# A change to a kernel

A Trainium2 kernel in raw Bass. Each change is traced through the code before it is run; then its result is given, and at the end why.

## The inputs

From the reference program:

~~~python
D_MODEL = 1024
BATCH = 1
SEQ = 256
DEPTH = 1
HEAD_DIM = 64
GRID_W = 64
NA_HEADS = 8
NA_KH_MAX = 8
NA_KW = 16
NA_QCB = NA_KW
NA_SPAN = 2 * NA_KW
SW_HEADS = 8
SW_KV_HEADS = 2
SW_WINDOW = 128
SW_BLOCK = 128
T5_BUCKETS = 32
T5_MAX_DIST = 128
FFN_HIDDEN = -(-8 * D_MODEL // (3 * 256)) * 256
A_W = NA_HEADS * HEAD_DIM
B_QW = SW_HEADS * HEAD_DIM
B_KVW = SW_KV_HEADS * HEAD_DIM
IN_WIDTHS = [A_W, A_W, A_W, B_QW, B_KVW, B_KVW, D_MODEL, D_MODEL]
IN_WIDTH = sum(IN_WIDTHS)
IN_SPLITS = list(np.cumsum(IN_WIDTHS)[:-1])
RMS_EPS = 1e-6
NEG_INF = -1e30
CHUNK = 64
MIX_WIDTH = D_MODEL
RET_WIDTH = MIX_WIDTH // 2
RWKV_WIDTH = MIX_WIDTH - RET_WIDTH
RET_HEADS = 4
RET_HEAD_DIM = RET_WIDTH // RET_HEADS
RWKV_HEAD_DIM = 64
RWKV_HEADS = RWKV_WIDTH // RWKV_HEAD_DIM
DECAY_LORA = 64
AAA_LORA = 64
GATE_LORA = 128
RWKV_COLS = 3 * RWKV_WIDTH + DECAY_LORA + AAA_LORA + GATE_LORA
IN_COLS = 4 * RET_WIDTH + RWKV_COLS
N_GROUPS = 4
EXPERTS_PER_GROUP = 8
TOP_K = 2
def setup_inputs(seed=0):
    out = dict(first_inputs(seed))
    for name, value in second_inputs(seed + 1).items():
        if name != "x":
            out[name + "_2"] = value
    return out
def setup_inputs(seed=0):
    import zlib
    import numpy as np
    out = dict(_drawn_inputs(seed))
    spreads = {}
    factors = {'q_norm_a': 3.502,
     'k_norm_a': 3.23,
     'q_norm_b': 4.144,
     'k_norm_b': 4.974,
     'sink_b': 6.514,
     't5_table': 3.097,
     'ret_gn_gain_2': 3.738,
     'rwkv_k_k_2': 3.939,
     'rwkv_gn_gain_2': 7.001,
     'norm2_gain_2': 2.877,
     'b_route_group_2': 8.0,
     'b_route_expert_2': 3.577,
     'final_norm_gain_2': 2.852}
    for name, (base, spread) in spreads.items():
        noise = np.random.default_rng([zlib.crc32(name.encode()), seed]).standard_normal(out[name].shape)
        drawn = base * np.exp(spread * noise) if base else spread * noise
        out[name] = __import__('jax').numpy.asarray(drawn.astype(out[name].dtype))
    for name, factor in factors.items():
        out[name] = (out[name] * factor).astype(out[name].dtype)
    return out
~~~

## The kernel

This version passes the check below. Parts that the changes do not touch are left out, as marked.

~~~python
from contextlib import ExitStack
import numpy as np
import concourse.bass as bass
from concourse import mybir
F32 = mybir.dt.float32
F32R = mybir.dt.float32r
I32 = mybir.dt.int32
ALU = mybir.AluOpType
ACT = mybir.ActivationFunctionType
AX = mybir.AxisListType.X
P = 128
T = 256
NT = T // P
D = 1024
DK = D // P
HD = 64
GRID_W = 64
EPS = 1e-6
NEG = -1e30
A_W = 512
NQKV = 3 * A_W + 512 + 256
FFN = 2816
FFK = FFN // P
REL = 2 * T - 1
EXT = T + P
KW = 16
RET_H, RET_D = 4, 128
RW_H = 8
CH = 64
NCH = T // CH
DECAY = float(np.exp(-0.5))
FTC = 14
E = 32
EG = 4
CAP = 32
NG = E // EG
DE = 512
ROUNDS = T // CAP
QK_SUMS = ((192, 32), (224, 20))
SLOT = 4096
NSLOT = 3
QUAD = 2 * SLOT
NQ = 4
B0 = NSLOT * SLOT
def layout(*fields, base=0):
    at, out = base, {}
    for name, size in fields:
        out[name] = (at, at + size)
        at += size
    out["end"] = at
    return out
# ... lines 52 to 54 left out
LF = layout(("hTh", FFK * T), ("hTl", FFK * T), ("silu", 1024), base=B0)
LM = layout(("M", 14 * 1024), ("fT", FTC * 257), ("RT", 2048), ("gap", 498), ("N", 4096), base=B0)
LE = layout(("G", 256), ("Gw", 256), ("GT", 256), ("sg", 512), ("h", 512), ("hT", 512), base=NQ * QUAD)
ARENA = max(L1["end"], LM["end"], LE["end"])
CHUNK = 2048
def place(lo):
    return (lo, lo + CHUNK // 2)
W_SIG = (place(L1["sig"][0]), place(L1["sig"][0] + CHUNK))
W_QK = place(L1["qaT"][0])
W_NAT = (L1["nat"][0], L1["nat"][0] + NQKV)
W_PROB, W_PROBT, W_SPARE = (place(L1[n][0]) for n in ("prob", "probT", "spare"))
W_RING = tuple(place(SLOT + n * CHUNK) for n in range(2))
W_FFN = place(LF["end"])
assert LM["N"] == (W_PROBT[0], W_SPARE[0] + CHUNK) and L1["prob"][0] >= LF["end"] + 3 * CHUNK
CST = layout(("ident", 128), ("reset", T), ("winm", 64), ("wina", 64), ("slot", CAP), ("desc4", 4), ("desc32", 32),
# ... lines 70 to 72 left out
COLS = layout(("norm0", 8), ("norm1", 8), ("norm2", 8), ("norm3", 8), ("qa", 1), ("ka", 1), ("qb", 1), ("kb", 1),
              ("mu", FTC), ("w0", 4), ("a0", 4), ("k_k", 4), ("k_a", 4), ("r_k", 4))
ROWS = layout(("sink", 8), ("brt", 36), ("ret_gn", 512), ("rw_gn", 512))
def constants():
    c = np.zeros((P, CST["end"]), np.float32)
    def put(name, a):
        lo, hi = CST[name]
        c[:, lo:hi] = np.asarray(a, np.float32).reshape(P, hi - lo)
# ... lines 81 to 115 left out
def t5_one_hot():
    rel = np.arange(-(T - 1), T)
    half, exact = 16, 8
    n = np.abs(rel)
    large = exact + (np.log(np.maximum(n, 1) / exact) / np.log(128 / exact) * (half - exact)).astype(np.int32)
    bucket = (rel > 0) * half + np.where(n < exact, n, np.minimum(large, half - 1))
    m = np.zeros((33, REL), np.float32)
    m[bucket, np.arange(REL)] = 1.0
    m[32] = np.where(n <= 128, 0.0, NEG)
    return m
def plan_fills():
    f = []
    def add(who, *key):
        f.append((key, who))
    def norm():
        for t in range(NT):
            for b in range(2):
                add("dve", "nt", 0, t, b)
    def turn_qk(*names):
        for s in names:
            for t in range(NT):
                add("act", "qkT", s, t)
# ... lines 138 to 196 left out
    for u in range(3):
        for c in range(2):
            add("act", "p2", u, c)
    for s in ("q", "k"):
        for t in range(NT):
            add("act", "rT", s, t)
    for j in range(3):
        add("dve", "rs", j)
    add("act", "p2", 3, 0)
    for t in range(NT):
        add("dve", "ro", t)
    add("act", "p2", 3, 1)
    for w in ("A", "B", "K", "V"):
        for t in range(NT):
# ... lines 211 to 234 left out
        for t, par in Y_AFTER.get(c, ()):
# ... lines 236 to 252 left out
Y_AFTER = {2: ((0, 0),), 3: ((0, 1), (1, 0), (1, 1))}
RW_ORDER = (6, 2, 3, 0, 1, 4, 5)
INVERSE = (("P2", "act"), ("P2T", "dve"), ("X1", "dve"), ("P4", "act"), ("P4T", "dve"), ("X2", "dve"),
           ("P8T", "act"), ("X3", "dve"), ("T16T", "act"), ("Z1", "act"), ("X4", "dve"), ("T32T", "act"),
           ("Z2", "act"), ("X5", "dve"), ("TT", "act"))
INV_EXTRA = {"X3": ("Aak",), "T32T": ("Arb",), "TT": ("Ark",)}
def build(nc, A, out):
# ... lines 260 to 267 left out
    MB = [b for b in range(8) if b not in last]
    MB += sorted(last)
    with ExitStack() as ctx:
        def sb(name, shape, dt=F32):
            return ctx.enter_context(nc.sbuf_tensor(name, shape, dt))
        def sem(name):
            return ctx.enter_context(nc.semaphore(name))
        def sb_rounded(name, shape):
            offset = -(-nc.sbuf_base // 32) * 32
            whole = sb(name, shape)
            return whole, nc.alloc_sbuf_tensor_at(name + "_rounded", shape, F32R, offset=offset)
# ... lines 279 to 283 left out
        x = sb("x", [P, NT, D])
        xn = sb("xn", [P, NT, D])
        featT, featR = sb_rounded("featT", [P, DK, T])
        featL, featLR = sb_rounded("featL", [P, DK, T])
# ... lines 288 to 297 left out
        psum = ctx.enter_context(nc.psum_tensor("psum", [P, 8, 512], F32))
        def area(lay, name, *shape, of=None):
            lo, hi = lay[name]
            v = (arena if of is None else of)[:, lo:hi]
            if len(shape) == 2:
                v = v.rearrange("p (a b) -> p a b", a=shape[0])
            elif len(shape) == 3:
                v = v.rearrange("p (a b c) -> p a b c", a=shape[0], b=shape[1])
            elif len(shape) == 4:
                v = v.rearrange("p (a b c d) -> p a b c d", a=shape[0], b=shape[1], c=shape[2])
            return v
        def piece(lo, *shape, of=None):
            n = int(np.prod(shape))
            return area({"v": (lo, lo + n)}, "v", *shape, of=of)
        def con(name):
            lo, hi = CST[name]
            return cst[:, lo:hi]
        def colp(name, k=None):
            lo, hi = COLS[name]
            return cols[:, lo:hi] if k is None else cols[:, lo + k:lo + k + 1]
        def row(name):
            lo, hi = ROWS[name]
            return rows[:, lo:hi]
# ... lines 321 to 363 left out
        WT = piece(M0 + 2048 * 2 + 1024, 4, T)
# ... lines 365 to 367 left out
        S = piece(LM["RT"][0], NCH, 4, 64)
        PC = sb("PC", [P, 4, NCH])
# ... lines 370 to 372 left out
        GT = area(LE, "GT", NT, P)
# ... lines 374 to 451 left out
        RPB = rpb.shape[1]
        rpb_copies = nc.dram_tensor("rpb_copies", (8, GRID_W, RPB), F32, kind="Internal").ap()
        t5_copies = nc.dram_tensor("t5_copies", (8, P, REL), F32, kind="Internal").ap()
        def kxn(w, lo, n):
            return w[:, lo:lo + n].rearrange("(k p) n -> p k n", p=P)
        units, uname = [], {}
        def unit(name, *parts):
            uname[name] = len(units)
            units.append(parts)
# ... lines 461 to 478 left out
        for u in range(4):
            unit(("p2", u), (0, DK, 512, kxn(w_in2, 512 * u, 512)))
        for n in range(2):
            unit(("wo2", n), (0, DK, 512, kxn(A["w_out_2"], 512 * n, 512)))
# ... lines 483 to 499 left out
        for u in range(4):
            last_fill[("p2", u)] = ("p2", u, 1)
        last_fill[("down", 5)] = ("down", 1, 1)
        names = list(uname)
        def wview(name, part=0, of=None):
            n = uname[name]
            off, k, w, _ = units[n][part]
            return piece((n % NSLOT) * SLOT + off, k, w, of=of)
        chunks, chunk_of, chunk_last = [], {}, []
        def chunk(name, c, view, hi, last, by):
            chunk_of[name, c] = len(chunks)
            chunks.append((name, view, hi, by))
            chunk_last.append(last)
        def cols256(name, c):
            return lambda of: wview(name, 0, of)[:, :, 256 * c:256 * c + 256]
# ... lines 515 to 541 left out
        for n in range(8):
            chunk(("p2", n // 2), n % 2, cols256(("p2", n // 2), n % 2), ring[(n + len(RW_ORDER)) % 3], ("p2", n // 2, n % 2),
                  "pool")
        for n in range(4):
            chunk(("wo2", n // 2), n % 2, cols256(("wo2", n // 2), n % 2), W_RING[n % 2], ("wo2", n // 2, n % 2), "dve")
        before, lo_level, taken, made = [], [], {}, {"dve": 0, "pool": 0}
# ... lines 548 to 552 left out
        def hi_view(g):
            _, view, hi, _ = chunks[g]
            view, rounded, high = view(arena), view(ring_r), hi_r[hi]
            k, n = view.shape[1], view.shape[2]
            step = hi[1] - hi[0]
            if step == CHUNK // 2:
                return high[:].rearrange("p (k n) -> p k n", k=k), view, rounded
            high = high[:].rearrange("p (a r) -> p a r", a=2)[:, :, 0:CHUNK // 2].rearrange("p a (k n) -> p a k n", n=n)
            return [high] + [w.rearrange("p (a k) n -> p a k n", a=2) for w in (view, rounded)]
        def hi_cols(g, k, lo, n):
            _, view, hi, _ = chunks[g]
            at_ = k * view(arena).shape[2] + lo
            at_ = hi[at_ // (CHUNK // 2)] - hi[0] + at_ % (CHUNK // 2)
            return hi_r[hi][:, at_:at_ + n]
        def lo_cols(g, k, lo, n):
            return chunks[g][1](ring_r)[:, k, lo:lo + n]
        def wait_chunk_read(eng, g):
            if chunk_last[g]:
                wait_filled(eng, *chunk_last[g])
            else:
                name, c = next(key for key, n in chunk_of.items() if n == g)
                eng.wait_ge(down_read, 2 * name[1] + c + 1)
        def wait_split(eng, g):
            eng.wait_ge(lo_ready[chunks[g][3]], lo_level[g])
        def low_part(eng, tensor_tensor, g):
            eng.wait_ge(hi_ready, g + 1)
            high, view, low = hi_view(g)
            tensor_tensor(low, view, high.bitcast(F32), ALU.subtract).then_inc(lo_ready[chunks[g][3]], 1)
        def wait_filled(eng, *key):
            eng.wait_ge(filled, index[key] + 1)
        def wait_emptied(eng, *key):
            eng.wait_ge(emptied[who_of[key]], turn[key] + 1)
        def bank(*key):
            return psum[:, index[key] % 8, :]
        class Steps:
            def __init__(self, eng, s):
                self.eng, self.sem, self.n, self.drains = eng, s, 0, 0
            def link(self, ins):
                ins.then_inc(self.sem, 1)
                self.n += 1
                self.eng.wait_ge(self.sem, self.n)
            def empty(self, who, ins, *key):
                assert who_of[key] == who and turn[key] == self.drains, (key, turn[key], self.drains)
                self.drains += 1
                ins.then_inc(emptied[who], 1)
                self.eng.wait_ge(emptied[who], self.drains)
        PARAMS_IN = 16 * 5
        block = ctx.enter_context(nc.Block())
        moe_w = {"gate": A["w_gate_2"], "up": A["w_up_2"], "down": A["w_down_2"]}
        QUADS_PER_GROUP = 6
        ALLQ = NG * QUADS_PER_GROUP
        def quad_slot(q):
            return (2, 3, 1, 0)[q % NQ]
        @block.sync
        def _(sp):
# ... lines 608 to 624 left out
            def load_quad(pair, q):
                gp, q6 = q // QUADS_PER_GROUP, q % QUADS_PER_GROUP
                kind, half = ("gate", "up", "down")[q6 // 2], q6 % 2
                for j in range(EG):
                    e = pair * (2 * EG) + (gp * EG + j)
                    if isinstance(e, int):
                        w = moe_w[kind][e]
                    else:
                        w = moe_w[kind][bass.ds(e, 1)].rearrange("a k n -> (a k) n")
                    w = w[:, 512 * half:512 * half + 512] if kind == "down" else w[512 * half:512 * half + 512, :]
                    nc.sync.dma_start(quad[quad_slot(q)][:, j], w.rearrange("(k p) n -> p k n", p=P))\
                        .then_inc(quad_in[quad_slot(q)], 16)
# ... lines 637 to 661 left out
            for t in range(NT):
                sp.wait_ge(out_ready, t + 1)
                nc.sync.dma_start(out[t * P:(t + 1) * P, :], xn[:, t, :]).then_inc(out_done, 16)
            sp.wait_ge(out_done, 16 * NT)
        @block.gpsimd
# ... lines 667 to 689 left out
        def _(pe):
            at = [0]
            def begin(*key):
                n = index[key]
                assert n == at[0], (key, n, at[0])
                at[0] += 1
                if n >= 8:
                    wait_emptied(pe, *fills[n - 8][0])
                return psum[:, n % 8, :]
            def end(ins):
                ins.then_inc(filled, 1)
            mm, tr = nc.tensor.matmul, nc.tensor.transpose
            def transposes(key, sources, ready):
                b = begin(*key).rearrange("p (k q) -> p k q", q=P)
                ready()
                for k, s in enumerate(sources):
                    ins = tr(b[:, k, :], s, ident)
                end(ins)
            def norm_T():
                for t in range(NT):
                    for h in range(2):
                        transposes(("nt", 0, t, h), [xn[:, t, (4 * h + k) * P:(4 * h + k + 1) * P] for k in range(4)],
                                   lambda: pe.wait_ge(xn_ready, t + 1))
            def resid_T(n, j, *written):
                def ready():
                    for key in written:
                        wait_emptied(pe, *key)
                transposes(("nt", n, j), [x[:, t, (2 * j + k) * P:(2 * j + k + 1) * P] for k in range(2) for t in range(NT)],
                           ready)
            def spread(n):
                b = begin("rb", n)
                pe.wait_ge(diag_ready, n)
                end(mm(b[:, 0:T], con("ones"), diag.rearrange("p t q -> p (t q)"), start=True, stop=True))
            def mm3(o, lhs, rhs, start, stop):
                mm(o, lhs[0], rhs[0], start=start, stop=False, skip_group_check=True)
                mm(o, lhs[0], rhs[1], start=False, stop=False, skip_group_check=True)
                return mm(o, lhs[1], rhs[0], start=False, stop=stop, skip_group_check=True)
            def project(key, name, c):
                b = begin(*key).rearrange("p (t n) -> p t n", t=NT)
                g = chunk_of[name, c]
                wait_split(pe, g)
                for t in range(NT):
                    for k in range(DK):
                        ins = mm3(b[:, t, :], [f[:, k, t * P:(t + 1) * P] for f in (featR, featLR)],
                                  [part(g, k, 0, 256) for part in (hi_cols, lo_cols)], k == 0, k == DK - 1)
                end(ins)
            def features(key, name, c, feats):
                b = begin(*key).rearrange("p (f t) -> p f t", f=2)
                g = chunk_of[name, c]
                wait_split(pe, g)
                for f in range(2):
                    for k in range(DK):
                        ins = mm3(b[:, f, :], [part(g, k, P * f, P) for part in (hi_cols, lo_cols)],
                                  [r[:, k, :] for r in feats], k == 0, k == DK - 1)
                end(ins)
# ... lines 745 to 748 left out
            def turn_qk(*names):
                for name in names:
                    s = ("qa", "ka", "qb", "kb").index(name)
                    for t in range(NT):
                        if name == "kb":
                            src = [kdup[:, t, kv, :] for kv in range(2)]
                        else:
                            src = [nat[:, t, offs[name] + P * k:offs[name] + P * (k + 1)] for k in range(4)]
                        transposes(("qkT", name, t), src, lambda: pe.wait_ge(qk_ready, 2 * s + t + 1))
# ... lines 758 to 767 left out
            def turn_out(br, t):
                transposes(("oT", br, t), [xn[:, t, 512 * br + P * k:512 * br + P * (k + 1)] for k in range(4)],
                           lambda: wait_emptied(pe, "PV", 4 * br + 2 * t + 1))
            def scores(i):
# ... lines 772 to 783 left out
            def turned(i):
                for par in range(2):
                    b = begin("PT", i, par).rearrange("p (a k q) -> p a k q", a=2, k=2)
                    pe.wait_ge(exp_ready, 2 * i + par + 1)
                    for pair in range(2):
                        for kt in range(NT):
                            ins = tr(b[:, pair, kt, :], prob[:, i % 2, par, pair, kt * P:(kt + 1) * P], ident)
                    end(ins)
            def weighted(i):
                br, t, g = i // 4, i // 2 % 2, i % 2
                b = begin("PV", i)
                for par in range(2):
                    wait_emptied(pe, "PT", i, par)
                for h in range(4):
                    for kt in range(NT):
                        v0 = 2176 + 64 * g if br else 1024 + 64 * (4 * g + h)
                        ins = mm(b[:, 64 * h:64 * h + 64], probT[:, 2 * (i % 2) + h % 2, h // 2, kt, :],
                                 nat[:, kt, v0:v0 + 64], start=kt == 0, stop=kt == NT - 1)
                end(ins)
# ... lines 803 to 864 left out
            def lora_up(name, lo, sem_, src):
                for h in range(2):
                    b = begin(name, h).rearrange("p (f t) -> p f t", f=2)
                    pe.wait_ge(sem_, 1)
                    for f in range(2):
                        c = 2 * h + f
                        ins = mm(b[:, f, :], lora[lo:lo + 64, P * c:P * c + P], src, start=True, stop=True)
                    end(ins)
# ... lines 873 to 884 left out
            for u in range(3):
                for c in range(2):
                    project(("p2", u, c), ("p2", u), c)
            for s, name in enumerate(("q", "k")):
                for t in range(NT):
                    transposes(("rT", name, t), [retn[:, t, 512 * s + P * k:512 * s + P * (k + 1)] for k in range(4)],
                               lambda: pe.wait_ge(rot_ready, t + 1))
            for j in range(3):
# ... lines 893 to 901 left out
                end(ins)
            project(("p2", 3, 0), ("p2", 3), 0)
            for t in range(NT):
                b = begin("ro", t)
# ... lines 906 to 911 left out
                end(ins)
            project(("p2", 3, 1), ("p2", 3), 1)
            src = {"A": At, "B": BhT, "K": KhT, "V": f_v}
            for w in "ABKV":
# ... lines 916 to 925 left out
            def mat(name):
                lhs, rhs = sides[name]
                for t in range(NT):
                    for par in range(2):
                        b = begin("mat", name, t, par).rearrange("p (i q) -> p i q", i=4)
                        for i in range(4):
                            r = slice(64 * par, 64 * par + 64)
                            ins = mm(b[:, i, :], lhs[r, i, t * P:(t + 1) * P], rhs[r, i, t * P:(t + 1) * P],
                                     start=True, stop=True)
                        end(ins)
# ... lines 936 to 988 left out
            def state_add(b, c, side, right):
                t, r = c // 2, slice(64 * (c % 2), 64 * (c % 2) + 64)
                for h in range(8):
                    par, i = h % 2, h // 2
                    ins = mm(b[64 * par:64 * par + 64, i, :], natl[side][r, t, 64 * h:64 * h + 64], right(r, t, par, i),
                             start=side == "K" and i == 0, stop=side == "B", skip_group_check=True)
                return ins
            def outputs(t, par):
                b = begin("Y", t, par)
                for p2 in range(2):
                    wait_emptied(pe, "U", 2 * t + 1, p2)
                    wait_emptied(pe, "mat", "Ark", t, p2)
                for i in range(4):
                    h = 2 * i + par
# ... lines 1003 to 1047 left out
            for h in range(2):
                for t in range(NT):
                    transposes(("mT", t, h), [xn[:, t, (4 * h + k) * P:(4 * h + k + 1) * P] for k in range(4)],
                               lambda: pe.wait_ge(mixed_ready, t + 1 + NT * h))
            wait_emptied(pe, "mT", 1, 1)
# ... lines 1053 to 1084 left out
            def moe_group(r, pair, gp):
                n = r * NG + pair * 2 + gp
                base = r * ALLQ + pair * 12 + gp * 6
                def quad_ready(q):
                    pe.wait_ge(quad_in[quad_slot(q)], r * (12 * 64) + pair * (3 * 64) + (q // NQ + 1) * 64)
                    return quad[quad_slot(q)]
                pe.wait_ge(onehot_ready, n + 1)
                for kb in range(2):
                    b = psum[:, MB[6 + kb], :].rearrange("p (k s) -> p k s", k=4)
                    for k in range(4):
                        for t in range(NT):
                            ins = mm(b[:, k, :], xn[:, t, (4 * kb + k) * P:(4 * kb + k + 1) * P],
                                     G[:, t].rearrange("p e s -> p (e s)"), start=t == 0, stop=t == NT - 1)
                    ins.then_inc(gathered, 1)
# ... lines 1099 to 1133 left out
            def moe_round(r):
                with pe.Fori(0, NG // 2) as pair:
                    for gp in range(2):
                        moe_group(r, pair, gp)
# ... lines 1138 to 1147 left out
        def _(act):
# ... lines 1149 to 1151 left out
            def squares(n, ready):
                fn(warm[:], eps_col[:, 0:1], ACT.Sqrt)
                for t in range(NT):
                    ready(t)
                    s = st[:, 2 * n + t:2 * n + t + 1]
                    a.link(fn(xn[:, t, :], x[:, t, :], ACT.Square, accum_out=s))
                    fn(s, s, ACT.Sqrt, scale=1.0 / D, bias=eps_col[:, 0:1]).then_inc(rms_ready, 1)
            n_roots = [0]
            def root(lo, n, d, k):
                n_roots[0] += 1
                act.wait_ge(var_ready, n_roots[0])
                s = st[:, lo:lo + n]
                fn(s, s, ACT.Sqrt, scale=1.0 / d, bias=eps_col[:, k:k + 1]).then_inc(root_ready, 1)
            def high_part(g, *also):
                name = chunks[g][0]
                if g == 0:
                    act.wait_ge(first_in, 16)
                else:
                    act.wait_ge(slot_in[uname[name] % NSLOT], unit_level[uname[name]])
                if before[g] is not None:
                    wait_chunk_read(act, before[g])
                for key in also:
                    wait_filled(act, *key)
                high, view, _ = hi_view(g)
                fn(high, view, ACT.Copy).then_inc(hi_ready, 1)
            def high_resid(n, j):
                wait_emptied(act, "nt", n, j)
                low, high = (ffn_v, ffn_parts[0]) if n == 1 else (featL, featR)
                fn(high[:, 2 * j:2 * j + 2, :], low[:, 2 * j:2 * j + 2, :], ACT.Copy).then_inc(feat_hi, 1)
            def spread(n):
                wait_filled(act, "rb", n)
                empty(fn(inv_rows, bank("rb", n)[:, 0:T], ACT.Copy), "rb", n)
            def high_features():
                for t in range(NT):
                    for h in range(2):
                        wait_emptied(act, "nt", 0, t, h)
                        fn(featR[:, 4 * h:4 * h + 4, t * P:(t + 1) * P],
                           featL[:, 4 * h:4 * h + 4, t * P:(t + 1) * P], ACT.Copy).then_inc(feat_hi, 1)
# ... lines 1190 to 1208 left out
            def qk_moved(*names):
                for name in names:
                    nk = 2 if name == "kb" else 4
                    for t in range(NT):
                        wait_filled(act, "qkT", name, t)
                        empty(fn(dsts[name][:, :, t * P:(t + 1) * P],
                                 bank("qkT", name, t)[:, 0:nk * P].rearrange("p (k q) -> p k q", k=nk),
                                 ACT.Copy, scale=colp(name)), "qkT", name, t)
            act.wait_ge(ident_in, 32)
            for n in range(9):
# ... lines 1219 to 1231 left out
                if n == 5:
                    root(*QK_SUMS[0], HD, 0)
            def high_moved(*key):
                h, t = key[1:] if key[0] == "oT" else (key[2], key[1])
                wait_filled(act, *key)
                fn(featR[:, 4 * h:4 * h + 4, t * P:(t + 1) * P],
                   bank(*key).rearrange("p (k q) -> p k q", k=4), ACT.Copy).then_inc(feat_hi, 1)
            def gates(br):
                g = sig[:, :, 1024 * br:1024 * br + 1024]
                fn(g, g, ACT.Sigmoid).then_inc(gates_ready, 1)
            first = {n: chunk_of[n, 0] for n in (("p1", 5), ("br", 0), ("wo", 0), ("ffn", 0), ("down", 0), ("rw", 3), ("p2", 0),
                                              ("wo2", 0))}
            root(*QK_SUMS[1], HD, 0)
            for i in range(9):
                if i >= 1:
# ... lines 1247 to 1279 left out
                high_part(first["wo", 0] + n)
            for h in range(2):
                for t in range(NT):
                    high_moved("yT", t, h)
            high_part(first["wo", 0] + 3)
            high_resid(1, 0)
            high_part(first["ffn", 0])
            high_resid(1, 1)
            high_part(first["ffn", 0] + 1)
            for j in range(2, 4):
                high_resid(1, j)
            squares(1, lambda t: wait_emptied(act, "wo", 1, 1))
            for n in range(2, 4):
                high_part(first["ffn", 0] + n)
            spread(1)
            for u in range(FFK // 2):
                high_part(first["ffn", 0] + 2 * u + 4)
                wait_emptied(act, "gate", u)
                fn(silu_t[:, u % 2, :], silu_t[:, u % 2, :], ACT.Silu).then_inc(silu_done, 1)
                high_part(first["ffn", 0] + 2 * u + 5)
                act.wait_ge(h_scaled, u + 1)
                fn(hT_parts[0][:, 2 * u:2 * u + 2, :], hTl[:, 2 * u:2 * u + 2, :], ACT.Copy).then_inc(hT_hi, 1)
            for g in range(first["down", 0] + 4, first["rw", 3] + 1):
                high_part(g)
            for j in range(4):
                high_resid(2, j)
            high_part(first["rw", 3] + 1)
            squares(2, lambda t: wait_emptied(act, "down", t, 1))
            high_part(first["rw", 3] + 2)
            for n, c in enumerate(RW_ORDER):
                high_part(first["rw", 3] + n + 3)
                if c == 6:
                    spread(2)
                if c == 2:
                    act.wait_ge(lerp_ready, 1)
                    fn(tanh_w[:], fT[0:64, 12, 1:257], ACT.Tanh).then_inc(lora_act, 1)
                    fn(sig_g[:], fT[:, 13, 1:257], ACT.Sigmoid).then_inc(lora_act, 1)
                if c == 3:
                    for name, dst, bias in (("z", sw, "w0"), ("za", sa, "a0")):
                        for h in range(2):
                            wait_filled(act, name, h)
                            b = bank(name, h).rearrange("p (f t) -> p f t", f=2)
                            a.link(fn(dst[:, 2 * h, :], b[:, 0, :], ACT.Sigmoid, bias=colp(bias, 2 * h)))
                            empty(fn(dst[:, 2 * h + 1, :], b[:, 1, :], ACT.Sigmoid, bias=colp(bias, 2 * h + 1)), name, h)
                    act.wait_ge(kk_ready, 1)
                    fn(kk2, kk, ACT.Square).then_inc(kk2_ready, 1)
                if c == 0:
                    for h in range(2):
                        wait_filled(act, "ss", h)
                        empty(fn(kk2[:, 2 * h:2 * h + 2, :].rearrange("p a b -> p (a b)"), bank("ss", h), ACT.Sqrt), "ss", h)
                if c == 1:
                    act.wait_ge(scan_ready, 1)
                    a.link(fn(Einv, Ls, ACT.Exp, scale=DECAY))
                    a.link(fn(Ein, Ls, ACT.Exp, scale=-DECAY))
                    fn(Eex, Le, ACT.Exp, scale=-DECAY).then_inc(decay_ready, 1)
            def ret_move(u, c):
                wait_filled(act, "p2", u, c)
                if 2 * u + c + 3 < 8:
                    high_part(first["p2", 0] + 2 * u + c + 3)
                lo = 512 * u + 256 * c
                b = bank("p2", u, c).rearrange("p (t n) -> p t n", t=NT)
                for t in range(NT):
                    ins = fn(retn[:, t, lo:lo + 256], b[:, t, :], ACT.Silu if u == 3 else ACT.Copy, scale=st[:, 4 + t:5 + t])
                    if t == 0:
                        a.link(ins)
                empty(ins, "p2", u, c)
            for u in range(3):
                for c in range(2):
                    ret_move(u, c)
            for name, dst in (("q", rqT), ("k", rkT)):
                for t in range(NT):
                    wait_filled(act, "rT", name, t)
                    empty(fn(dst[:, :, t * P:(t + 1) * P], bank("rT", name, t).rearrange("p (k q) -> p k q", k=4), ACT.Copy),
                          "rT", name, t)
            ret_move(3, 0)
            ret_move(3, 1)
            for t in range(NT):
                root(48, RET_H, RET_D, 1)
            for w in "ABKV":
                for t in range(NT):
                    wait_filled(act, "natl", w, t)
                    empty(fn(natl[w][:, t, :], bank("natl", w, t), ACT.Copy), "natl", w, t)
            for n in range(2):
                high_part(first["wo2", 0] + n, ("p2", 3, 1))
            dst = {"P2": P2, "P4": P4, "P8T": P8T, "T16T": TT, "T32T": TT, "TT": TT, "Z1": Z, "Z2": Z}
            for name, who in INVERSE:
                if who == "act":
                    for t in range(NT):
                        for par in range(2):
                            key = ("inv", name, t, par)
                            wait_filled(act, *key)
                            empty(fn(dst[name][:, t, 4 * par:4 * par + 4, :].rearrange("p i q -> p (i q)"), bank(*key),
                                     ACT.Copy), *key)
                if name == "Z2":
                    for t in range(NT):
                        wait_filled(act, "Q", t)
                        empty(fn(Qn[:, t, :], bank("Q", t), ACT.Copy), "Q", t)
                    for t in range(NT):
                        wait_filled(act, "gn", t)
                        empty(fn(gnat[:, t, :], bank("gn", t), ACT.Copy), "gn", t)
            for t in range(NT):
                wait_filled(act, "WT", t)
                empty(fn(WT[:, :, t * P:(t + 1) * P], bank("WT", t).rearrange("p (i q) -> p i q", i=4), ACT.Copy), "WT", t)
            for c in range(NCH):
                r = slice(64 * (c % 2), 64 * (c % 2) + 64)
                wait_filled(act, "U", c, 1)
                empty(fn(Un[r, c // 2, 1, :], bank("U", c, 1)[r, 0:256], ACT.Copy), "U", c, 1)
                for t, par in Y_AFTER.get(c, ()):
                    wait_filled(act, "Y", t, par)
                    yv = ynat[:, t, :].rearrange("p (i a v) -> p i a v", i=4, a=2)[:, :, par, :]
                    empty(fn(yv, bank("Y", t, par)[:, 0:256].rearrange("p (i v) -> p i v", i=4), ACT.Copy), "Y", t, par)
            for t in range(NT):
                root(48, RW_H, 64, 2)
            for h in range(2):
                for t in range(NT):
                    high_moved("mT", t, h)
            for n in range(2, 4):
                high_part(first["wo2", 0] + n)
            squares(3, lambda t: wait_emptied(act, "wo2", 1, 1))
            act.wait_ge(route_ready, 1)
            a.link(fn(rt[:, 480:488], rt[:, 480:488], ACT.Exp))
            fn(rt[:, 488:490], rt[:, 488:490], ACT.Exp).then_inc(exp_ready, 1)
            def moe_group(r, pair, gp):
                n = r * NG + pair * 2 + gp
                base = r * ALLQ + pair * 12 + gp * 6
                act.wait_ge(quads_read, base + 2)
                fn(sg, psum[:, MB[4], :], ACT.Silu).then_inc(silu_ready, 1)
                act.wait_ge(hT_filled, n + 1)
                fn(hhT.rearrange("p k s -> p (k s)"), psum[:, MB[7], :], ACT.Copy).then_inc(hT_ready, 1)
                act.wait_ge(quads_read, base + 5)
                fn(dd[:, 0, :], psum[:, MB[4], :], ACT.Copy).then_inc(d0_ready, 1)
            def moe_round(r):
                with act.Fori(0, NG // 2) as pair:
                    for gp in range(2):
                        moe_group(r, pair, gp)
            act.wait_ge(count_ready, 1)
            moe_round(0)
            most = act.value_load(cnt[0:1, 0:1], min_val=0, max_val=T)
            with act.If(most > CAP):
                with act.Fori(1, ROUNDS) as r:
                    with act.If(most > r * CAP):
                        moe_round(r)
            squares(4, lambda t: act.wait_ge(resid_ready, t + 1))
        @block.vector
        def _(dve):
            v = Steps(dve, dve_step)
            link = v.link
            empty = lambda ins, *key: v.empty("dve", ins, *key)
            tt, ts, stt = nc.vector.tensor_tensor, nc.vector.tensor_scalar, nc.vector.scalar_tensor_tensor
            red = nc.vector.tensor_reduce
            roots = [0]
            def root(ins, ap):
                ins.then_inc(var_ready, 1)
                roots[0] += 1
                dve.wait_ge(root_ready, roots[0])
                link(nc.vector.reciprocal(ap, ap))
            def inverse(n, t):
                dve.wait_ge(rms_ready, NT * n + t + 1)
                s = st[:, 2 * n + t:2 * n + t + 1]
                link(nc.vector.reciprocal(s, s))
                return s
            def norm():
                for t in range(NT):
                    ts(xn[:, t, :], x[:, t, :], inverse(0, t), None, ALU.mult).then_inc(xn_ready, 1)
            def diagonals(n):
                for t in range(NT):
                    ins = ts(diag[:, t, :], ident, inverse(n, t), None, ALU.mult)
                    if t == 0:
                        link(ins)
                ins.then_inc(diag_ready, 1)
            def resid_gain(n, j):
                wait_filled(dve, "nt", n, j)
                v_ = (None, ffn_v, featL, router_in)[n][:, 2 * j:2 * j + 2, :]
                empty(tt(v_, bank("nt", n, j).rearrange("p (k q) -> p k q", k=2), bc(colp(f"norm{n}")[:, 2 * j:2 * j + 2], T),
                         ALU.mult), "nt", n, j)
            def resid_low(n, j):
                highs[0] += 1
                dve.wait_ge(feat_hi, highs[0])
                v_, high, low = (ffn_v, *ffn_parts) if n == 1 else (featL, featR, featLR)
                cols_ = slice(2 * j, 2 * j + 2)
                tt(low[:, cols_, :], v_[:, cols_, :], high[:, cols_, :].bitcast(F32), ALU.subtract).then_inc(feat_lo, 1)
            highs = [0]
            def norm_T(*weights):
                places = [(t, h) for t in range(NT) for h in range(2)]
                view = lambda f, t, h: f[:, 4 * h:4 * h + 4, t * P:(t + 1) * P]
                for t, h in places:
                    wait_filled(dve, "nt", 0, t, h)
                    gain = bc(colp("norm0")[:, 4 * h:4 * h + 4], P)
# ... lines 1468 to 1475 left out
            def low_moved(*key):
                h, t = key[1:] if key[0] == "oT" else (key[2], key[1])
                highs[0] += 1
                dve.wait_ge(feat_hi, highs[0])
                empty(tt(featLR[:, 4 * h:4 * h + 4, t * P:(t + 1) * P], bank(*key).rearrange("p (k q) -> p k q", k=4),
                         featR[:, 4 * h:4 * h + 4, t * P:(t + 1) * P].bitcast(F32), ALU.subtract), *key)
            def bc(ap, n):
                return ap.unsqueeze(len(ap.shape)).to_broadcast([*ap.shape, n])
# ... lines 1484 to 1491 left out
            for units_, (s_lo, s_n), lows in zip((((0, 0, 8), (1, 512, 8)), ((3, 1536, 8), (4, 2048, 2))), QK_SUMS, ((6, 7), ())):
                at = s_lo
                sums_of = []
                for u, lo, H in units_:
# ... lines 1496 to 1502 left out
                    if at < s_lo + s_n:
                        link(ins)
                        for g in lows:
                            low_part(dve, tt, g)
                root(ins, st[:, s_lo:s_lo + s_n])
                for u, lo, H in units_:
                    s_both = sums_of.pop(0)
# ... lines 1510 to 1546 left out
            def weighted(i):
# ... lines 1548 to 1559 left out
                wait_filled(dve, "PV", i)
                dst = xn[:, t, 512 * br + 256 * g:512 * br + 256 * g + 256].rearrange("p (a b d) -> p a b d", a=2, b=2)
                empty(tt(dst, bank("PV", i)[:, 0:256].rearrange("p (a b d) -> p a b d", a=2, b=2),
                         bc(s.rearrange("p (b a) -> p a b", b=2), 64), ALU.mult), "PV", i)
# ... lines 1564 to 1630 left out
            def rw_move(c):
                wait_filled(dve, "rw", c)
                empty(tt(fT[:, 2 * c:2 * c + 2, 1:257], bank("rw", c).rearrange("p (f t) -> p f t", f=2), rows2, ALU.mult), "rw", c)
            def lerp(c0, n, diff=dtmp):
                cur = fT[:, c0:c0 + n, 1:257]
                link(tt(diff[:, 0:n, :], fT[:, c0:c0 + n, 0:256], cur, ALU.subtract))
                for c in range(n):
                    link(stt(fT[:, c0 + c, 1:257], diff[:, c, :], colp("mu", c0 + c), fT[:, c0 + c, 1:257],
                             ALU.mult, ALU.add))
            def percol(name):
                return bc(colp(name), T)
# ... lines 1642 to 1645 left out
            rw_move(3)
            lerp(4, 4)
            tt(kk, f_k, percol("k_k"), ALU.mult).then_inc(kk_ready, 1)
            wait_emptied(dve, "z", 1)
            for c in range(4):
                link(nc.vector.tensor_tensor_scan(Ls[:, c, :], con("reset"), sw[:, c, :], 0.0, ALU.mult, ALU.add))
            tt(Le, Ls, sw, ALU.subtract).then_inc(scan_ready, 1)
            rw_move(0)
            wait_emptied(dve, "za", 1)
            for c in range(4):
                link(ts(dtmp[:, c, :], sa[:, c, :], 1.0, colp("k_a", c), ALU.subtract, ALU.mult))
            wait_emptied(dve, "ss", 1)
            link(ts(kk2, kk2, 1e-12, None, ALU.max))
            link(nc.vector.reciprocal(kk2, kk2))
            link(tt(kk, kk, kk2, ALU.mult))
            link(stt(kp, dtmp, 1.0, f_k, ALU.add, ALU.mult))
            link(tt(sa, kk, sa, ALU.mult))
            rw_move(1)
            lerp(0, 4)
            link(tt(rk, f_r, kp, ALU.mult))
            link(tt(rk, rk, percol("r_k"), ALU.mult))
            dve.wait_ge(decay_ready, 1)
            link(nc.vector.tensor_copy(PC[:], Ein.rearrange("p f (c s) -> p f c s", c=NCH)[:, :, :, CH - 1]))
            link(stt(At, kk, -1.0, Eex, ALU.mult, ALU.mult))
            link(tt(Bt, sa, Einv, ALU.mult))
            link(tt(f_k, kp, Einv, ALU.mult))
            link(tt(f_r, f_r, Ein, ALU.mult))
            for dst, src in ((BhT, Bt), (KhT, f_k)):
                for c in range(4):
                    ins = tt(dst[:, c, :].rearrange("p (c s) -> p c s", c=NCH), src[:, c, :].rearrange("p (c s) -> p c s", c=NCH),
                             bc(PC[:, c, :], CH), ALU.mult)
                    link(ins)
            rw_move(4)
            rw_move(5)
            lerp(8, 4, kk)
            dve.sem_inc(rw_ready, 1)
            for t in range(NT):
                wait_emptied(dve, "p2", 1, 1)
                xy = retn[:, t, 0:1024].rearrange("p (h c d) -> p h c d", h=8, c=2)
                x1, x2 = xy[:, :, 0, :], xy[:, :, 1, :]
                w4 = xn[:].rearrange("p t (a h d) -> p (t a) h d", a=2, h=8)
                cos = con("cos")[:, 64 * t:64 * t + 64].unsqueeze(1).to_broadcast([P, 8, 64])
                sin = con("sin")[:, 64 * t:64 * t + 64].unsqueeze(1).to_broadcast([P, 8, 64])
                link(tt(w4[:, 0], x1, cos, ALU.mult))
                link(tt(w4[:, 1], x2, sin, ALU.mult))
                link(tt(w4[:, 2], x1, sin, ALU.mult))
                link(tt(w4[:, 3], x2, cos, ALU.mult))
                link(tt(x1, w4[:, 0], w4[:, 1], ALU.subtract))
                tt(x2, w4[:, 2], w4[:, 3], ALU.add).then_inc(rot_ready, 1)
            for j in range(3):
                wait_filled(dve, "rs", j)
                dst = (rsc[0][:, 2 * j:2 * j + 2, :] if j < 2 else rsc[1]).rearrange("p a b -> p (a b)")
                lo = CST["dec"][0] + 512 * j
                empty(tt(dst, bank("rs", j), cst[:, lo:lo + 512], ALU.mult), "rs", j)
            def head_norm(y, work, H, src, emptied_key):
                d = 512 // H
                per = lambda ap: ap.rearrange("p (h d) -> p h d", h=H)
                s = st[:, 32:32 + H]
                q = st[:, 48:48 + H]
                link(red(s, per(src), AX, ALU.add))
                link(ts(s, s, 1.0 / d, None, ALU.mult))
                ins = tt(per(y), per(src), bc(s, d), ALU.subtract)
                if emptied_key:
                    empty(ins, *emptied_key)
                else:
                    link(ins)
                link(tt(work, y, y, ALU.mult))
                root(red(q, per(work), AX, ALU.add), q)
                link(tt(per(y), per(y), bc(q, d), ALU.mult))
            dve.wait_ge(rot_ready, NT)
            for t in range(NT):
                wait_filled(dve, "ro", t)
                y = xn[:, t, 0:512]
                head_norm(y, xn[:, t, 512:1024], RET_H, bank("ro", t), ("ro", t))
                link(tt(y, y, row("ret_gn"), ALU.mult))
                wait_emptied(dve, "p2", 3, 1)
                tt(y, y, retn[:, t, 1536:2048], ALU.mult).then_inc(mixed_ready, 1)
            wait_filled(dve, "bonus")
            empty(nc.vector.tensor_copy(bonus, bank("bonus")[:, 0:16]), "bonus")
            for n in range(2):
                low_part(dve, tt, chunk_of[("wo2", 0), n])
            def masked(dst, name, m, t, par, last):
                mask = con(m).unsqueeze(1).to_broadcast([P, 4, P])
                ins = tt(dst[:, t, 4 * par:4 * par + 4, :], bank("mat", name, t, par).rearrange("p (i q) -> p i q", i=4),
                         mask, ALU.mult)
                if last:
                    empty(ins, "mat", name, t, par)
            def mat(name, *outs):
                for t in range(NT):
                    for par in range(2):
                        wait_filled(dve, "mat", name, t, par)
                        for n, (dst, m) in enumerate(outs):
                            masked(dst, name, m, t, par, n == len(outs) - 1)
            dve.wait_ge(mixed_ready, NT)
            mat("AT", (AdT, "mAdT"), (o16T, "m16T"), (o32T, "m32T"))
            for t in range(NT):
                for par in range(2):
                    wait_filled(dve, "mat", "A", t, par)
                    masked(Ad, "A", "mAd", t, par, True)
                    hs = slice(4 * par, 4 * par + 4)
                    tt(X[:, t, hs, :], Ad[:, t, hs, :], ident.unsqueeze(1).to_broadcast([P, 4, P]), ALU.add)\
                        .then_inc(x0_ready, 1)
            dst = {"P2T": P2T, "P4T": P4T}
            extra = {"Aak": (AakT, "mlt"), "Arb": (ArbT, "mle"), "Ark": (ArkT, "mle")}
            for name, who in INVERSE:
                if who == "dve":
                    for t in range(NT):
                        for par in range(2):
                            key = ("inv", name, t, par)
                            wait_filled(dve, *key)
                            hs = slice(4 * par, 4 * par + 4)
                            flat = lambda m: m[:, t, hs, :].rearrange("p i q -> p (i q)")
                            if name in dst:
                                empty(nc.vector.tensor_copy(flat(dst[name]), bank(*key)), *key)
                            else:
                                dve.wait_ge(x0_ready, 2 * t + par + 1)
                                empty(tt(flat(X), flat(X), bank(*key), ALU.add), *key)
                for e in INV_EXTRA.get(name, ()):
                    mat(e, extra[e])
            for c in range(NCH):
                r = slice(64 * (c % 2), 64 * (c % 2) + 64)
                if c in (1, 2):
                    t, g = c - 1, gnat[:, c - 1, :]
                    per = lambda ap: ap.rearrange("p (h d) -> p h d", h=RW_H)
                    wait_emptied(dve, "gn", t)
                    link(tt(per(bonus_v[:, t, :]), per(natl["V"][:, t, :]), bc(bonus[:, 8 * t:8 * t + 8], 64), ALU.mult))
                    link(tt(bonus_v[:, t, :], bonus_v[:, t, :], g, ALU.mult))
                    link(tt(g, g, row("rw_gn"), ALU.mult))
                wait_filled(dve, "U", c, 0)
                empty(nc.vector.tensor_copy(Un[r, c // 2, 0, :], bank("U", c, 0)[r, 0:256]), "U", c, 0)
                if c < NCH - 1:
                    if c:
                        link(tt(S[:, c + 1], S[:, c], bc(PC[:, :, c], 64), ALU.mult))
                    wait_filled(dve, "St", c)
                    b = bank("St", c)[:, 0:256].rearrange("p (i v) -> p i v", v=64)
                    if c == 0:
                        empty(nc.vector.tensor_copy(S[:, 1], b), "St", 0)
                    else:
                        empty(tt(S[:, c + 1], S[:, c + 1], b, ALU.add), "St", c)
            for t in range(NT):
                for par in range(2):
                    wait_emptied(dve, "Y", t, par)
                y, w = ynat[:, t, :], ytmp[:, t, :]
                head_norm(y, w, RW_H, y, None)
                link(tt(y, y, gnat[:, t, :], ALU.mult))
                tt(xn[:, t, 512:1024], y, bonus_v[:, t, :], ALU.add).then_inc(mixed_ready, 1)
            for h in range(2):
                for t in range(NT):
                    low_moved("mT", t, h)
            for n in range(4):
                wait_filled(dve, "wo2", n // 2, n % 2)
# ... lines 1797 to 1804 left out
            def work(*shape):
                n = int(np.prod(shape))
                ap = rt[:, at[0]:at[0] + n]
                at[0] += n
                if len(shape) == 2:
                    ap = ap.rearrange("p (a b) -> p a b", a=shape[0])
                if len(shape) == 3:
                    ap = ap.rearrange("p (a b c) -> p a b c", a=shape[0], b=shape[1])
                return ap
# ... lines 1814 to 1828 left out
            def first_max(dst, vals, mx, scratch_, desc, n):
                link(red(mx, vals, AX, ALU.max))
                link(tt(scratch_, vals, bc(mx, n), ALU.is_equal))
                link(tt(scratch_, scratch_, con(desc).unsqueeze(1).to_broadcast([P, NT, n]), ALU.mult))
                link(red(cm, scratch_, AX, ALU.max))
                link(tt(dst, scratch_, bc(cm, n), ALU.is_equal))
# ... lines 1835 to 1846 left out
            for t in range(NT):
                ts(xn[:, t, :], x[:, t, :], st[:, 6 + t:7 + t], None, ALU.mult).then_inc(xn_ready, 1)
            dve.wait_ge(exp_ready, 16 + 1)
            link(red(gp, e4, AX, ALU.add))
# ... lines 1851 to 1895 left out
            MOE_STEPS = 3
            moe_base = v.n
            def moe_round(r):
                with dve.Fori(0, NG // 2) as pair:
                    for g in range(2):
                        moe_group(r, pair, g)
# ... lines 1902 to 1920 left out
            for t in range(NT):
# ... lines 1922 to 1925 left out
                gain = featT[:, 0:4, :].rearrange("p a b -> p (a b)")
                stt(xn[:, t, :], x[:, t, :], s, gain, ALU.mult, ALU.mult).then_inc(out_ready, 1)
def kernel(**inputs):
    import concourse.bacc as _bacc
# ... lines 1930 to 1956 left out
    A = {k: nc.dram_tensor(f"in_{k}", a.shape, F32, kind="ExternalInput").ap() for k, a in arrays.items()}
    out = nc.dram_tensor("out", (T, D), F32, kind="ExternalOutput").ap()
# ... lines 1959 to 1962 left out
~~~

## The check

Each version is built for the chip and then run in the instruction-level simulator with its race detector on. The run must end, and the outputs must be finite and agree with the reference within bounds. A version can fail by a data race, a semaphore race, a deadlock, NaN or inf, wrong values, a read of memory that it has not written, or a refusal by the build. The simulator fills memory that was never written with NaN and refuses most reads of bytes that still belong to an earlier tile.

## Change 1, to the kernel above

~~~diff
--- before.py
+++ after.py
@@ -1352,9 +1352,9 @@
                     empty(fn(dst[:, :, t * P:(t + 1) * P], bank("rT", name, t).rearrange("p (k q) -> p k q", k=4), ACT.Copy),
                           "rT", name, t)
             ret_move(3, 0)
+            for t in range(NT):
+                root(48, RET_H, RET_D, 1)
             ret_move(3, 1)
-            for t in range(NT):
-                root(48, RET_H, RET_D, 1)
             for w in "ABKV":
                 for t in range(NT):
                     wait_filled(act, "natl", w, t)
@@ -1388,8 +1388,8 @@
                     wait_filled(act, "Y", t, par)
                     yv = ynat[:, t, :].rearrange("p (i a v) -> p i a v", i=4, a=2)[:, :, par, :]
                     empty(fn(yv, bank("Y", t, par)[:, 0:256].rearrange("p (i v) -> p i v", i=4), ACT.Copy), "Y", t, par)
-            for t in range(NT):
-                root(48, RW_H, 64, 2)
+                    if par == 1:
+                        root(48, RW_H, 64, 2)
             for h in range(2):
                 for t in range(NT):
                     high_moved("mT", t, h)
~~~

### Trace

1. Hunk by hunk.
 - Hunk 1, activation queue: both `root(48, RET_H, RET_D, 1)` calls move from after `ret_move(3, 1)` to between `ret_move(3, 0)` and `ret_move(3, 1)`. Touched: `var_ready`, `root_ready`, `st[:, 48:52]`, and the time at which the bank of `("p2", 3, 1)` is drained (`emptied["act"]`).
 - Hunk 2, activation queue: the `for t` loop of `root(48, RW_H, 64, 2)` goes, and the same call enters the `Y_AFTER` loop under `if par == 1`. Touched: `st[:, 48:56]`, `var_ready`, `root_ready`, and the drains of `("Y", 1, 0)` and `("Y", 1, 1)`.

2. Build-time bookkeeping in hunk 1. `Steps.empty` asserts `turn[key] == self.drains`. `root` calls neither `empty` nor `link`, so the activation drains keep the order rT, p2 3 0, p2 3 1, natl. `n_roots` is a plain count and still rises by two here. No assertion changes.

3. Operands. `root` executes `act.wait_ge(var_ready, n_roots[0])`, then `Sqrt` in place on `st[:, 48:52]`. `ret_move(3, 1)` reads `st[:, 4:5]` and `st[:, 5:6]` and writes `retn` columns 1792 to 2047. The two share no bytes, and swapping them opens no memory hazard. `ret_move(3, 0)` issues no `high_part`, since 6 + 0 + 3 = 9 is not below 8. The high part of chunk 7 is issued at u=2, c=0, before the moved roots, so the split behind `project(("p2", 3, 1), ...)` is not held up by them on this queue.

4. Can the first moved root be served? Let R be the root count before this region. Activation waits for `var_ready >= R+1`. Vector, at t=0, runs `wait_filled(dve, "ro", 0)` and enters `head_norm`, whose `root(red(q, per(work), AX, ALU.add), q)` increments `var_ready` to R+1. TensorE issues `project(("p2", 3, 0), ...)` and then both `ro` fills before the `p2 3 1` projection, so `ro 0` does not depend on that projection. Activation then takes the square root and increments `root_ready`. Vector passes `dve.wait_ge(root_ready, roots[0])`. The first trip is served.

5. Can the second one? Activation goes directly to its next root and waits for `var_ready >= R+2`. The only increment that could provide it is the `red` in Vector's `head_norm` for t=1. Vector is still in trip t=0. After `link(tt(y, y, row("ret_gn"), ALU.mult))` it meets `wait_emptied(dve, "p2", 3, 1)`. That expands to `eng.wait_ge(emptied[who_of[key]], turn[key] + 1)`. The owner is "act", by `add("act", "p2", 3, 1)`.

6. Could that level be reached some other way? `emptied["act"]` rises only through activation's `empty`. With `("p2", 3, 0)` drained it stands at `turn[("p2", 3, 0)] + 1`. The next activation drain is `("p2", 3, 1)`, because only Vector's `ro` keys lie between them in the plan. That last increment sits in `ret_move(3, 1)`, now behind the second root. Vector waits for activation's drain, and activation waits for Vector's t=1 reduction. TensorE cannot help: it only fills the bank. In the former order the drain preceded both roots, so Vector's wait was already on its way to being met. The cycle closes on every schedule.

7. Hunk 2, if it were reached. `Y_AFTER` is `{2: ((0, 0),), 3: ((0, 1), (1, 0), (1, 1))}`. At c=2 par is 0 and no root is issued. At c=3 the roots follow `(0, 1)` and `(1, 1)`, two in all, matching the two `head_norm` calls. The question is whether a root before `("Y", 1, 0)` blocks similarly. Vector's t=0 trip waits for `("Y", 0, 0)` and `("Y", 0, 1)` only, both already drained, and `("U", 3, 1)` is drained earlier in the same c=3 trip. After the root it does no wait on an activation drain until t=1, where `("Y", 1, par)` is wanted. Activation by then has left its first root and drains them, then issues the second. The statistic bytes are reused in Vector's own order, after it has taken the first root. This hunk closes.

8. Left out: part of `outputs` and the `ro` matmul bodies. They do not supply either semaphore in the cycle, whose increments are both printed.

9. Weighing. The only fault found is the mutual wait in hunk 1: activation on `var_ready` at R+2, Vector on `emptied["act"]` for `("p2", 3, 1)`. It is independent of timing, comes before hunk 2, and no new memory conflict precedes it. The forecast is that the run stops in a deadlock.

Verdict before the run: it deadlocks (chance of passing: 2 in 100).

### Result

The version deadlocked.

~~~text
DeadlockException: Deadlock detected!
simulate(): machine quiescent with 20 timeline(s) still parked — deadlock:
  core 0 I-161: parked on SemWait { wait: SyncWait { sync_type: semaphore, id: 122, ant_name: Some("psum_filled"), wait_mode: sem_ge_imm, wait_value: Some(266), wait_reg: None }, receive_overhead_ns: 0 }
  core 0 I-4725: parked on SemWait { wait: SyncWait { sync_type: semaphore, id: 124, ant_name: Some("psum_emptied_dve"), wait_mode: sem_ge_imm, wait_value: Some(102), wait_reg: None }, receive_overhead_ns: 12 }
  core 0 I-7015: parked on SemWait { wait: SyncWait { sync_type: semaphore, id: 128, ant_name: Some("var_ready"), wait_mode: sem_ge_imm, wait_value: Some(4), wait_reg: None }, receive_overhead_ns: 8 }
  core 0 I-8140: parked on SemWait { wait: SyncWait { sync_type: semaphore, id: 123, ant_name: Some("psum_emptied_act"), wait_mode: sem_ge_imm, wait_value: Some(54), wait_reg: None }, receive_overhead_ns: 7 }
[cut]
~~~

## Trying a fix

Steps 5 and 6 found it. The activation queue is parked on `var_ready` at 4, R+2 with R = 2 from the two `QK_SUMS` roots; Vector is parked on `psum_emptied_act` at 54, the drain of `("p2", 3, 1)`. Only the second root must follow `ret_move(3, 1)`.

~~~diff
--- before.py
+++ after.py
@@ -1353,7 +1353,7 @@
                           "rT", name, t)
             ret_move(3, 0)
-            for t in range(NT):
-                root(48, RET_H, RET_D, 1)
+            root(48, RET_H, RET_D, 1)
             ret_move(3, 1)
+            root(48, RET_H, RET_D, 1)
             for w in "ABKV":
                 for t in range(NT):
~~~

The first root needs only `ro` 0, and `ret_move(3, 1)` then releases Vector before the second root asks for `var_ready` at 4. Root counts and drain order stay unchanged. The risk is hunk 2, not reached before: after its first root Vector may write `xn[:, 0, 512:1024]` while `("Y", 1, 0)` is still being computed, and views in left-out lines could alias it. Its waits close, and an alias there seems unlikely. Chance of passing: 88 in 100.

The patched version passed the check.

The run confirms that splitting the two roots around `ret_move(3, 1)` cures the fault; the patched version was not run on a chip. It gives up half of hunk 1: the second root is back behind that drain. Hunk 2 ran in full for the first time and passed, but no run tested it alone. The forecast's aliasing worry was a guess at left-out views; no race was reported.

## Why change 1 failed

The rule is that a queue takes its waits in order, and an increment queued behind a blocked wait cannot release the queue that must lift that wait. It comes from the code's own in-order waits. Before the change, `ret_move(3, 1)` stood ahead of both roots, so Vector's first trip never waited for a drain queued behind either root's wait on `var_ready`. In the printed lines those waits have no other source of increments, so a chip would be expected to hang too (not run); the Trainium skill's page on debugging hangs lists unsatisfiable semaphore waits as a cause.

The trace in hindsight. The forecast of a deadlock was right, and steps 5 and 6 decided it. Step 7's clearing of the `if par == 1` roots was still open in the failing run, which stopped earlier. The patched version leaves those roots as hunk 2 placed them and passed in the simulator, which agrees with step 7. Step 8 names left-out lines, but the cycle does not rest on them.

To carry over. When semaphore waits are moved ahead of a signal, such as a PSUM drain, on one queue, walk the partner queue's loop trip by trip: a wait for that signal ahead of an increment that a moved wait needs, and that only the partner makes, closes a cycle, even if the first trip is served.
